# A change to a kernel

A Trainium2 kernel in raw Bass. Each change is traced through the code before it is run; then its result is given, and at the end why.

## The inputs

From the reference program:

~~~python
D_MODEL = 2048
BATCH = 1
SEQ = 512
DEPTH = 2
PLE_DIM = 256
HEAD_DIM = 128
NSA_HEADS = D_MODEL // 256
NSA_KV_GROUPS = 2
NSA_HPG = NSA_HEADS // NSA_KV_GROUPS
NSA_WIDTH = NSA_HEADS * HEAD_DIM
KV_W = NSA_KV_GROUPS * HEAD_DIM
CMP_LEN = 32
CMP_STRIDE = 16
SEL_BLOCK = 64
SEL_TOPK = 16
WINDOW = 512
Q_BLOCK = 128
HG_HEADS = D_MODEL // 256
HG_DK = 128
HG_DV = 128
HG_WIDTH = HG_HEADS * HG_DV
HG_CHUNK = 64
CONV_CH = D_MODEL
CONV_K = 31
N_EVEN = (DEPTH + 1) // 2
N_ODD = DEPTH // 2
DEEPNORM_ALPHA = (2.0 * DEPTH) ** 0.25
DEEPNORM_BETA = (8.0 * DEPTH) ** -0.25
LN_EPS = 1e-5
EVEN_SPLITS = (NSA_WIDTH, KV_W, KV_W, KV_W, KV_W, KV_W, KV_W, NSA_HEADS * 3, NSA_WIDTH,
               HG_HEADS * HG_DK, HG_HEADS * HG_DK, HG_WIDTH, HG_WIDTH)
EVEN_IN = sum(EVEN_SPLITS)
kernel_name = "hybrid_nsa_hgrn2_conformer_deepnorm"
_drawn_inputs = setup_inputs
def setup_inputs(seed: int = 0) -> dict:
    key = jax.random.key(seed)
    ks = jax.random.split(key, 24)
    def nrm(k, shape, scale):
        return jax.random.normal(k, shape, jnp.float32) * scale
    cw = CMP_LEN * HEAD_DIM
    return {
        'x': nrm(ks[0], (BATCH, SEQ, D_MODEL), 1.0),
        'p': nrm(ks[1], (DEPTH, BATCH, SEQ, PLE_DIM), 1.0),
        'ev_w_in': nrm(ks[2], (N_EVEN, D_MODEL, EVEN_IN), D_MODEL ** -0.5),
        'ev_cmp_pe_k': nrm(ks[3], (N_EVEN, CMP_LEN, HEAD_DIM), 0.1),
        'ev_cmp_w1_k': nrm(ks[4], (N_EVEN, cw, HEAD_DIM), cw ** -0.5),
        'ev_cmp_w2_k': nrm(ks[5], (N_EVEN, HEAD_DIM, HEAD_DIM), HEAD_DIM ** -0.5),
        'ev_cmp_pe_v': nrm(ks[6], (N_EVEN, CMP_LEN, HEAD_DIM), 0.1),
        'ev_cmp_w1_v': nrm(ks[7], (N_EVEN, cw, HEAD_DIM), cw ** -0.5),
        'ev_cmp_w2_v': nrm(ks[8], (N_EVEN, HEAD_DIM, HEAD_DIM), HEAD_DIM ** -0.5),
        'ev_hg_norm': 1.0 + nrm(ks[9], (N_EVEN, HG_WIDTH), 0.1),
        'hgrn_lb': nrm(ks[10], (N_EVEN, HG_HEADS * HG_DK), 1.0),
        'ev_w_out': nrm(ks[11], (N_EVEN, NSA_WIDTH + HG_WIDTH, D_MODEL),
                        (NSA_WIDTH + HG_WIDTH) ** -0.5 * DEEPNORM_BETA),
        'od_w_in': nrm(ks[12], (N_ODD, D_MODEL, 3 * CONV_CH), D_MODEL ** -0.5),
        'od_conv_w': nrm(ks[13], (N_ODD, CONV_K, CONV_CH), CONV_K ** -0.5),
        'od_conv_b': nrm(ks[14], (N_ODD, CONV_CH), 0.02),
        'od_ln_g': 1.0 + nrm(ks[15], (N_ODD, CONV_CH), 0.1),
        'od_ln_b': nrm(ks[16], (N_ODD, CONV_CH), 0.02),
        'od_w_out': nrm(ks[17], (N_ODD, CONV_CH, D_MODEL), CONV_CH ** -0.5 * DEEPNORM_BETA),
        'post_ln_g': 1.0 + nrm(ks[18], (DEPTH, D_MODEL), 0.1),
        'post_ln_b': nrm(ks[19], (DEPTH, D_MODEL), 0.02),
        'ple_w': nrm(ks[20], (DEPTH, PLE_DIM, D_MODEL), PLE_DIM ** -0.5),
        'ple_gate_w': nrm(ks[21], (DEPTH, D_MODEL, D_MODEL), D_MODEL ** -0.5),
    }
def setup_inputs(seed=0):
    import zlib
    import numpy as np
    out = dict(_drawn_inputs(seed))
    spreads = {}
    factors = {'ev_cmp_pe_k': 8.0,
     'ev_cmp_w1_k': 8.0,
     'ev_cmp_w2_k': 8.0,
     'ev_cmp_pe_v': 8.0,
     'ev_hg_norm': 4.736,
     'od_conv_b': 8.0,
     'od_ln_g': 3.973,
     'od_ln_b': 24.696}
    for name, (base, spread) in spreads.items():
        noise = np.random.default_rng([zlib.crc32(name.encode()), seed]).standard_normal(out[name].shape)
        drawn = base * np.exp(spread * noise) if base else spread * noise
        out[name] = __import__('jax').numpy.asarray(drawn.astype(out[name].dtype))
    for name, factor in factors.items():
        out[name] = (out[name] * factor).astype(out[name].dtype)
    return out
~~~

## The kernel

This version passes the check below. Parts that the changes do not touch are left out, as marked.

~~~python
import numpy as np
from contextlib import ExitStack
import concourse.bass as bass
from concourse import mybir
P = 128
T = 512
D = 2048
KC = D // P
NT = T // P
HEADS = 8
GROUPS = 2
HPG = HEADS // GROUPS
CMP_LEN, CMP_STRIDE = 32, 16
NCMP = T // CMP_STRIDE - 1
CONV_K = 31
# ... lines 16 to 32 stand in the diff
LEVELS = 8
HALF = P // 2
MASKS = P + len(HALVES) * HALF
C_LNG = 0
C_LNB = C_LNG + 32
C_CG = C_LNB + 32
# ... lines 39 to 51 left out
def constants():
# ... lines 53 to 58 left out
    tt = np.arange(NT)[None, :, None] * P + t[:, :, None]
# ... lines 60 to 63 left out
    masks[:, :P] = np.eye(P)
    s, u = np.arange(P)[:, None], np.arange(P)
    for e, half in enumerate(HALVES):
# ... lines 67 to 72 stand in the diff
    def n(self, off=0):
        return self.var * self.mul + (self.base + off) if self.mul else self.base + off
    def half(self, off=0):
        return self.var * (self.mul // 2) + (self.base // 2 + off) if self.mul else self.base // 2 + off
    def plus(self, k):
        return Idx(self.base + k, self.mul, self.var)
    @property
    def slot(self):
        return self.base % 2
def wait(eng, sem, value):
    if not isinstance(value, int) or value > 0:
        eng.wait_ge(sem, value)
def build(nc, xT, wall, w1, w2, pT, par_in, masks_in, out):
    F = mybir.dt.float32
    R = mybir.dt.float32r
# ... lines 88 to 92 left out
    with ExitStack() as ctx:
        def sb(name, shape, dt=F):
            return ctx.enter_context(nc.sbuf_tensor(name, shape, dt))
        sems = {}
        def S(name):
            if name not in sems:
                sems[name] = ctx.enter_context(nc.semaphore(name))
            return sems[name]
        w_raw = sb("w_raw", [P, 2, D])
        w_hi = sb("w_hi", [P, 2, D], R)
        w_lo = sb("w_lo", [P, 2, D], R)
        a_hi = sb("a_hi", [P, KC, T], R)
        a_lo = sb("a_lo", [P, KC, T], R)
        Y = sb("Y", [P, KC * T])
        Z = sb("Z", [P, KC * T])
        tmp = sb("tmp", [P, 2688])
        par = sb("par", [P, NPAR])
        msk = sb("msk", [P, MASKS], U8)
        ones = sb("ones", [P, P])
        p_hi = sb("p_hi", [P, PLE_K, T], R)
        p_lo = sb("p_lo", [P, PLE_K, T], R)
        bias = sb("bias", [P, T + NT * NCMP])
        kcT = sb("kcT", [P, GROUPS * NCMP])
        vc4 = sb("vc4", [P, GROUPS, P])
        gates = sb("gates", [P, 3 * HEADS, NT])
        mx = sb("mx", [P, 12])
        nmx = sb("nmx", [P, 12])
# ... lines 120 to 125 stand in the diff
            return par[:, ds(j + c, 1)] if not isinstance(j, int) else par[:, c + j:c + j + 1]
        def chunk(buf, j):
            return buf[:, ds(j * T, T)] if not isinstance(j, int) else buf[:, j * T:(j + 1) * T]
# ... lines 129 to 145 left out
        sq_h = rst_h = qg
# ... lines 147 to 149 left out
        AT = tmp[:, 4 * T:5 * T]
# ... lines 151 to 155 left out
        gT = tmp[0:3 * HEADS, 2 * T:3 * T]
        gel_k = tmp[:, 3 * T:3 * T + GROUPS * NCMP]
        gel_v = tmp[:, 3 * T + 64:3 * T + 64 + GROUPS * P]
# ... lines 159 to 167 stand in the diff
        conv_sg = tmp[:, 2 * UW + T:2 * UW + 2 * T]
        p_raw1 = Z[:, 14 * T:16 * T]
        POFF = (0, 128, 384, 768)
        TOFF = (0, 512, 1024, 896)
# ... lines 172 to 175 left out
        G = [pb("G0"), pb("G1")]
        X = [pb("X0"), pb("X1"), pb("X2")]
        TB = [pb("T0"), pb("T1"), pb("T2")]
        O = X[0]
        LEVEL_AT = ((X[1], 0), (X[2], 0), (X[2], 256), (TB[2], 0), (X[0], 0), (X[0], 256), (X[1], 0), (X[1], 256))
        LEVEL_BANK_DONE = (1, 3, 3, 4, 6, 6, 8, 8)
        SCORES = ((3, X[0], 0), (2, X[1], 0), (0, X[1], 3 * P), (1, X[2], 0))
        def drained(g):
            return S(f"bank_free{g.slot}"), g.half(1)
        def frees(ins, g):
# ... lines 186 to 191 stand in the diff
            return Idx(w.base - 6, w.mul, w.var)
        block = ctx.enter_context(nc.Block())
        @block.sync
        def _(sp):
            for n in range(4):
                at = slice(n * 4 * T, (n + 1) * 4 * T)
                sp.dma_start(Z[:, at], xT[:, at]).then_inc(S(f"x_landed{n}"), 16)
                if n < 2:
                    sp.dma_start(w_raw[:, n, :], wall[n]).then_inc(S(f"w_landed{n}"), 16)
            sp.wait_ge(S("w_split"), 1)
            sp.dma_start(w_raw[:, 0, :], wall[2]).then_inc(S("w_landed0"), 16)
# ... lines 203 to 208 left out
        def _(pool):
# ... lines 210 to 214 left out
            pool.wait_ge(S("p_split"), 1)
            pool.dma_start(p_raw0[:, 0:MASKS], masks_in).then_inc(S("msk_landed"), 16)
            for layer in range(2):
                for n in range(4):
# ... lines 219 to 224 stand in the diff
                    pool.dma_start(chunk(dst, j), chunk(Y, j)).then_inc(S(f"stored{layer}"), 16)
                if layer == 0:
                    pool.dma_start(p_raw1, pT[1]).then_inc(S("p1_landed"), 16)
                pool.wait_ge(S(f"stored{layer}"), 16 * KC)
        @block.tensor
        def _(pe):
            def mm(o, l, r, start=True, stop=True):
                return pe.matmul(o, l, r, start=start, stop=stop)
            def gemm(w, g, acts=None):
                pe.wait_ge(S("w_split"), w.n(1))
                wait(pe, S(f"bank_free{g.slot}"), g.half())
                o = G[g.slot][:, :]
                for k in range(KC):
                    if acts:
                        pe.wait_ge(S(acts), k + 1)
                    hi, lo = w_hi[:, w.slot, k * P:(k + 1) * P], w_lo[:, w.slot, k * P:(k + 1) * P]
                    mm(o, hi, a_hi[:, k, :], k == 0, False)
# ... lines 242 to 257 stand in the diff
                        at = (c * PLE_K + k) * P
                        hi, lo = w_hi[:, w.slot, at:at + P], w_lo[:, w.slot, at:at + P]
                        mm(o, hi, p_hi[:, k, :], k == 0, False)
                        mm(o, hi, p_lo[:, k, :], False, False)
                        last = mm(o, lo, p_hi[:, k, :], False, k == PLE_K - 1)
                    last.then_inc(S("gemm_done" if c == 7 else "ple_done"), 1)
# ... lines 264 to 266 left out
            for n in range(2):
                pe.wait_ge(S("w1k_landed" if n == 0 else "w1v_landed"), 16)
                pe.wait_ge(*drained(Idx(2 * n + 1)))
                for l in range(CMP_LEN):
                    last = mm(X[n][:, 0:GROUPS * NCMP], w1_sb[n][:, l * P:(l + 1) * P], blk[n][:, l, :],
# ... lines 272 to 277 left out
            for g in range(GROUPS):
                last = mm(TB[2][:, g * P:(g + 1) * P], gel_v[:, g * P:(g + 1) * P], w2_sb[:, P:2 * P])
# ... lines 280 to 282 left out
            for n in range(4):
# ... lines 284 to 286 left out
                for m in range(NT):
                    at = slice(m * P, (m + 1) * P)
                    last = pe.transpose(TB[n % 2][:, at], vT2[:, (n % 2) * T + m * P:(n % 2) * T + (m + 1) * P], ident)
# ... lines 290 to 347 left out
            def head(h, g, first=False):
# ... lines 349 to 395 left out
                for c in range(NT):
                    at = slice(c * P, (c + 1) * P)
                    last = pe.transpose(TB[0][:, at], viT[:, at], ident)
                last.then_inc(S("vi_turned"), 1)
                pe.wait_ge(S("kpT_ready"), h + 1)
                for c in range(NT):
                    at = slice(c * P, (c + 1) * P)
                    last = pe.transpose(TB[1][:, at], kpT[:, at], ident)
                last.then_inc(S("kp_turned"), 1)
# ... lines 405 to 410 left out
            head(0, 0, first=True)
            with pe.Fori(1, HPG) as h:
# ... lines 413 to 444 stand in the diff
            f = act.activation
            def split(w):
                act.wait_ge(*landed(w))
                if w.mul or w.base >= 2:
                    act.wait_ge(S("gemm_done"), w.n(-1))
                f(w_hi[:, w.slot, :], w_raw[:, w.slot, :], ACT.Copy).then_inc(S("w_hi"), 1)
            def high(j, sem):
                f(a_hi[:, j, :], chunk(Y, j), ACT.Copy).then_inc(S(sem), 1)
# ... lines 453 to 462 left out
            for i in range(1, 13):
# ... lines 464 to 474 left out
                if i == 6:
# ... lines 476 to 478 left out
                    src = X[1][:, 0:GROUPS * NCMP].rearrange("p (g n) -> p g n", g=GROUPS)
# ... lines 480 to 482 left out
            def prev_hz(h, hz):
                act.wait_ge(S("gemm_done"), hz.n(1))
                f(sg, G[hz.slot][:, :], ACT.Sigmoid).then_inc(S("sg_hz"), 1)
                act.wait_ge(S("vi_turned"), h)
                act.wait_ge(S("decay_q"), h)
                f(vi, TB[0][:, :], ACT.Copy).then_inc(S("vi_ready"), 1)
# ... lines 489 to 497 left out
            def head(h, first=False):
# ... lines 499 to 554 left out
                act.wait_ge(S("gemm_done"), w[4].n(1))
# ... lines 556 to 559 left out
                f(qg, gg, ACT.Exp).then_inc(S("decay_q"), 1)
                act.wait_ge(S("gap_k"), h + 1)
                f(kpT, kpT, ACT.Exp).then_inc(S("decay_k"), 1)
                for e in range(3, 7):
                    decay(e)
            head(0, first=True)
# ... lines 566 to 613 stand in the diff
                    frees(f(ln_sq[g.slot], G[g.slot][:, :], ACT.Sigmoid), g)
                w, g = W_GATE[layer], G_GATE[layer]
                for j in range(2):
                    split(Idx(w + j + 2))
                    gate(Idx(w + j), Idx(g + j), 0)
                with act.Fori(1, KC // 2 - 1) as i:
# ... lines 620 to 634 stand in the diff
                g = Idx(w.base - W_CONV + G_CONV, w.mul, w.var)
                act.wait_ge(S("gemm_done"), w.n(1))
                frees(f(chunk(Z, j), G[g.slot][:, :], ACT.Silu), g)
            def conv_slots(i, w, first=False):
                for k in range(6):
                    if not (first and k == 0):
                        split(w.plus(k + 1))
                    if k % 3 == 1:
                        b = w.plus(k - 1)
                        g = Idx(b.base - W_CONV + G_CONV, b.mul, b.var)
                        act.wait_ge(S("gemm_done"), b.n(1))
                        if k == 1 and not first:
                            act.wait_ge(*drained(Idx(g.base - 2, g.mul, g.var)))
                        if k == 4:
                            act.wait_ge(*drained(Idx(g.base - 2, g.mul, g.var)))
# ... lines 650 to 652 left out
                    if k == 0 and not first:
                        silu_z(w.plus(-1), i * 2 - 1)
# ... lines 655 to 672 stand in the diff
            tt, ts, stt = dve.tensor_tensor, dve.tensor_scalar, dve.scalar_tensor_tensor
            def split(w):
                dve.wait_ge(S("w_hi"), w.n(1))
                tt(w_lo[:, w.slot, :], w_raw[:, w.slot, :], w_hi[:, w.slot, :].bitcast(F), ALU.subtract).then_inc(S("w_split"), 1)
            def low(j, src, hi_sem, sem, n=None):
                dve.wait_ge(S(hi_sem), j + 1)
                tt(a_lo[:, j, :], src, a_hi[:, j, :].bitcast(F), ALU.subtract).then_inc(S(sem), 1)
            def p_low(raw, n):
                dve.wait_ge(S("p_hi"), n)
                tt(p_lo[:, :, :].rearrange("p k t -> p (k t)"), raw,
                   p_hi[:, :, :].rearrange("p k t -> p (k t)").bitcast(F), ALU.subtract).then_inc(S("p_split"), 1)
# ... lines 684 to 733 left out
            def prev_hz(h, hz):
                dve.wait_ge(S("kp_turned"), h)
                dve.tensor_copy(kp, TB[1][:, :]).then_inc(S("kp_ready"), 1)
                dve.wait_ge(S("sg_hz"), h)
                frees(tt(hz_s, G[hz.slot][:, :], sg, ALU.mult), hz)
# ... lines 739 to 755 left out
            def head(h, first=False):
# ... lines 757 to 899 left out
                tt(qg, qg, qq, ALU.mult).then_inc(S("q_decayed"), 1)
                dve.wait_ge(S("decay_k"), h + 1)
                tt(kpT, kpT, kk, ALU.mult).then_inc(S("kpT_ready"), 1)
# ... lines 903 to 906 left out
                for l in range(4, LEVELS):
                    take_level(l)
# ... lines 909 to 976 stand in the diff
                    dve.wait_ge(S("ple_gated"), n_gate)
                    tt(chunk(Y, j), chunk(Y, j), ln_sq[g.slot], ALU.add).then_inc(S(f"x_out{layer}"), 1)
                w, g = W_GATE[layer], G_GATE[layer]
                with dve.Fori(0, KC // 2 - 1) as i:
# ... lines 981 to 993 stand in the diff
            dve.wait_ge(S("history_set"), 2)
            dve.wait_ge(S("stored0"), 16 * KC)
            dve.wait_ge(S("x2_split"), KC)
            TAPS = (range(0, 11), range(11, 21), range(21, CONV_K))
            def taps(j, part, u):
                for n in TAPS[part]:
                    src = U[u][:, n:n + T]
                    cw = par[:, ds(j * CONV_K + (C_CW + n), 1)] if not isinstance(j, int) else pcol(C_CW + n, j * CONV_K)
                    acc = chunk(Y, j) if n % 2 == 0 else odd
                    if n == 0:
                        ts(acc, src, cw, pcol(C_CBIAS, j), ALU.mult, ALU.add).then_inc(S("tap"), 1)
                    elif n == 1:
                        ts(acc, src, cw, None, ALU.mult).then_inc(S("tap"), 1)
                    else:
                        dve.wait_ge(S("tap"), j * CONV_K + (n - 1))
                        stt(acc, src, cw, acc, op0=ALU.mult, op1=ALU.add).then_inc(S("tap"), 1)
                if part == 2:
# ... lines 1011 to 1018 stand in the diff
                dve.wait_ge(*drained(Idx(g.base - 1, g.mul, g.var)))
                frees(tt(U[u][:, CONV_K - 1:UW], G[g.slot][:, :], conv_sg, ALU.mult), g)
                dve.wait_ge(*drained(g))
# ... lines 1022 to 1029 left out
                        taps(i * 2, k - 2, 0)
                    if k < 2 and not first:
                        taps(i * 2 - 1, k + 1, 1)
# ... lines 1033 to 1051 stand in the diff
    return np.ascontiguousarray(a.reshape(-1, P, a.shape[-1]).transpose(1, 0, 2)).reshape(P, -1)
def tiles(w):
    n = w.shape[1] // P
    return w.reshape(KC, P, n, P).transpose(2, 1, 0, 3).reshape(n, P, D)
def kernel(x, p, ev_w_in, ev_cmp_pe_k, ev_cmp_w1_k, ev_cmp_w2_k, ev_cmp_pe_v, ev_cmp_w1_v, ev_cmp_w2_v, ev_hg_norm,
# ... lines 1057 to 1061 left out
    at, parts = 0, {}
# ... lines 1063 to 1065 left out
    kv = tiles(parts["kv"])
    kv = kv[[0, 1, 2, 3, 4, 5, 8, 9, 6, 7, 10, 11]]
    ng = tiles(np.concatenate([parts["ng"], np.zeros((D, P - 24), np.float32)], axis=1))
    heads = np.stack([tiles(parts[n]) for n in ("nq", "nz", "hf", "hq", "hi", "hz")], axis=1).reshape(-1, P, D)
    def ple(layer):
        w = np.asarray(ple_w)[layer].reshape(PLE_K, P, 2, 8, P)
        return w.transpose(2, 1, 3, 0, 4).reshape(2, P, D)
# ... lines 1073 to 1080 stand in the diff
    taps = np.asarray(od_conv_w)[0].reshape(CONV_K, KC, P).transpose(2, 1, 0).reshape(P, -1)
    par = np.concatenate([vec(post_ln_g), vec(post_ln_b), vec(od_ln_g), vec(od_ln_b), vec(od_conv_b), taps,
                          vec(ev_hg_norm), vec(hgrn_lb), np.asarray(ev_cmp_pe_k)[0].T, np.asarray(ev_cmp_pe_v)[0].T, cols], axis=1)
# ... lines 1084 to 1102 left out
~~~

## The check

Each version is built for the chip and then run in the instruction-level simulator with its race detector on. The run must end, and the outputs must be finite and agree with the reference within bounds. A version can fail by a data race, a semaphore race, a deadlock, NaN or inf, wrong values, a read of memory that it has not written, or a refusal by the build. The simulator fills memory that was never written with NaN and refuses most reads of bytes that still belong to an earlier tile.

## Change 1, to the kernel above

~~~diff
--- before.py
+++ after.py
@@ -16,17 +16,18 @@
 PLE_K = 2
 ALPHA = (2.0 * 2) ** 0.25
 EPS = 1e-5
+LAG = 6
 NEG = -1e30
 LN_FLOOR = 2.0 ** -63
 W_KV = 0
 W_HEAD = 13
-W_PLE = (61, 143)
-W_OUT = (63, 145)
+W_PLE = ((61, 78), (143, 160))
+W_OUT = (62, 144)
 W_GATE = (79, 161)
 W_CONV = 95
 W_TILES = 177
-G_PLE = (61, 157)
-G_OUT = (77, 173)
+G_PLE = ((61, 85), (157, 181))
+G_OUT = (69, 165)
 G_GATE = (93, 189)
 G_CONV = 109
 HALVES = (64, 32, 16, 8, 4, 2, 1)
@@ -67,6 +68,9 @@
         second = u[u % (2 * half) >= half]
         masks[:, P + e * HALF:P + (e + 1) * HALF] = (s // (2 * half) == second // (2 * half)) & (s % (2 * half) < half)
     return cols, masks
+LN_COUNTS = dict(
+    half_summed=8, shift_done=1, shift_ready=1, sums_set=3, centred=16, c_summed=15, squared=16, sq_summed=15, mean_sum=1,
+    var_sum=1, ln_step=6, var=1, ln_log=1, ln_guess=1, diag_d=1, diag_r=1, mean_spread=1, dev_spread=1, less_mean=16, normed=16)
 class Idx:
     def __init__(self, base, mul=0, var=0):
         self.base, self.mul, self.var = base, mul, var
@@ -120,6 +124,7 @@
         rsum = sb("rsum", [P, 12])
         rg = sb("rg", [P, 12])
         eglast = sb("eglast", [P, NT])
+        stat = sb("stat", [P, 5 * NT])
         lb = sb("lb", [P, 4, HEADS])
         ident = par[:, C_ID:C_ID + P]
         def pcol(c, j):
@@ -159,9 +164,11 @@
         w2_sb = tmp[:, 3 * T + 320:3 * T + 320 + 2 * P]
         w1_sb = [Y[:, 4096 * n:4096 * (n + 1)] for n in range(2)]
         ln_sq = [tmp[:, 0:T], tmp[:, T:2 * T]]
+        ln_shift = diag_d = tmp[:, 2 * T:3 * T]
+        ln_sqs = tmp[:, 3 * T:4 * T]
         ln_rst = tmp[:, 2 * T:3 * T]
         ln_v = tmp[:, 3 * T:4 * T]
-        ln_sum = tmp[:, 2108:2108 + T]
+        ln_sum = diag_r = tmp[:, 2108:2108 + T]
         UW = T + CONV_K - 1
         U = [tmp[:, n * UW:(n + 1) * UW] for n in range(2)]
         odd = tmp[:, 2 * UW:2 * UW + T]
@@ -186,6 +193,8 @@
             ins.then_inc(S(f"bank_free{g.slot}"), 1)
         def landed(w):
             return S(f"w_landed{w.slot}"), w.half(1) * 16
+        def after(name, layer, n):
+            return S(name), n + LN_COUNTS[name] * layer
         def head_tile(h, k):
             return Idx(W_HEAD + 6 * h + k) if isinstance(h, int) else Idx(W_HEAD + k, 6, h)
         def before(w):
@@ -219,6 +228,10 @@
                     pool.wait_ge(S(f"act_split{layer}"), 4 * (n + 1))
                     src = (xT, x2_dram)[layer][:, n * 4 * T:(n + 1) * 4 * T]
                     pool.dma_start(Y[:, n * 4 * T:(n + 1) * 4 * T], src).then_inc(S(f"res_landed{layer}_{n}"), 16)
+                for j in range(KC):
+                    pool.wait_ge(S(f"x1_hi{layer}"), j + 1)
+                    pool.tensor_tensor(a_lo[:, j, :], chunk(Y, j), a_hi[:, j, :].bitcast(F), ALU.subtract).then_inc(
+                        S(f"x1_split{layer}"), 1)
                 dst = (x2_dram, out)[layer]
                 with pool.Fori(0, KC) as j:
                     pool.wait_ge(S(f"x_out{layer}"), j + 1)
@@ -242,16 +255,37 @@
                     mm(o, hi, a_lo[:, k, :], False, False)
                     last = mm(o, lo, a_hi[:, k, :], False, k == KC - 1)
                 last.then_inc(S("gemm_done"), 1)
+            def gemm_pair(w, g, acts, between=None):
+                for k in range(KC + LAG):
+                    for n, kn in ((0, k), (1, k - LAG)):
+                        if not 0 <= kn < KC:
+                            continue
+                        wn, gn = Idx(w + n), Idx(g + n)
+                        if kn == 0:
+                            pe.wait_ge(S("w_split"), wn.n(1))
+                            pe.wait_ge(S(f"bank_free{gn.slot}"), gn.half())
+                        if n == 0:
+                            pe.wait_ge(S(acts), k + 1)
+                        o, at = G[gn.slot][:, :], slice(kn * P, (kn + 1) * P)
+                        hi, lo = w_hi[:, wn.slot, at], w_lo[:, wn.slot, at]
+                        mm(o, hi, a_hi[:, kn, :], kn == 0, False)
+                        mm(o, hi, a_lo[:, kn, :], False, False)
+                        last = mm(o, lo, a_hi[:, kn, :], False, kn == KC - 1)
+                        if kn == KC - 1:
+                            last.then_inc(S("gemm_done"), 1)
+                    if between and k in between:
+                        between[k]()
             def gemms(w, g, n):
                 with pe.Fori(0, n // 2) as i:
                     for k in range(2):
                         gemm(Idx(w + k, 2, i), Idx(g + k, 2, i))
-            def ple_pack(layer, u):
-                w = Idx(W_PLE[layer] + u)
-                pe.wait_ge(S("w_split"), w.n(1))
-                pe.wait_ge(S("p_split"), layer + 1)
-                for c in range(8):
-                    g = Idx(G_PLE[layer] + 8 * u + c)
+            def ple_pack(layer, u, cs=range(8)):
+                w = Idx(W_PLE[layer][u])
+                for c in cs:
+                    if c == 0:
+                        pe.wait_ge(S("w_split"), w.n(1))
+                        pe.wait_ge(S("p_split"), layer + 1)
+                    g = Idx(G_PLE[layer][u] + c)
                     pe.wait_ge(S(f"bank_free{g.slot}"), g.half())
                     o = G[g.slot][:, :]
                     for k in range(PLE_K):
@@ -413,32 +447,58 @@
                 head(h, 0)
             with pe.Fori(HPG, HEADS) as h:
                 head(h, 1)
-            ple_pack(0, 0)
+            ple_pack(0, 0, range(0, 4))
             state_sums(HEADS)
+            ple_pack(0, 0, range(4, 8))
             hgrn_out(HEADS)
-            ple_pack(0, 1)
-            pe.wait_ge(S("sq_ready"), HEADS)
-            mm(X[1][:, :], ones[:, :], sq_h).then_inc(S("ms_done"), 1)
-            def ln_stats(n):
-                pe.wait_ge(S("summed"), (n + 1) * KC)
+            def last_square():
+                pe.wait_ge(S("sq_ready"), HEADS)
+                mm(X[1][:, :], ones[:, :], sq_h).then_inc(S("ms_done"), 1)
+            def c_stats():
+                pe.wait_ge(S("summed"), KC)
                 mm(X[0][:, :], ones[:, :], ln_sum).then_inc(S("mean_done"), 1)
                 for j in range(KC):
-                    pe.wait_ge(S("ln_squared"), n * KC + j + 1)
+                    pe.wait_ge(S("ln_squared"), j + 1)
                     mm(X[2][:, :], ones[:, :], ln_sq[j % 2], j == 0, j == KC - 1).then_inc(S("ln_var"), 1)
-            def second_part(layer):
-                for w, g, acts in ((W_OUT, G_OUT, "act_split"), (W_GATE, G_GATE, "x1_split")):
-                    gemm(Idx(w[layer]), Idx(g[layer]), acts=f"{acts}{layer}")
-                    gemm(Idx(w[layer] + 1), Idx(g[layer] + 1))
-                    gemms(w[layer] + 2, g[layer] + 2, KC - 2)
-                    if w is W_OUT:
-                        ln_stats(2 * layer)
-            second_part(0)
-            gemm(Idx(W_CONV), Idx(G_CONV), acts="x2_split")
-            gemm(Idx(W_CONV + 1), Idx(G_CONV + 1))
+            def to_tokens(bank, a, b):
+                for m in range(NT):
+                    o, tokens = bank[:, m:m + 1], slice(m * P, (m + 1) * P)
+                    mm(o, a[:, tokens], ones[:, 0:1], True, False)
+                    last = mm(o, b[:, tokens], ones[:, 0:1], False, True)
+                return last
+            def second_part(layer, between=None):
+                w, g = W_OUT[layer], G_OUT[layer]
+                gemm_pair(w, g, f"act_split{layer}", between)
+                gemms(w + 2, g + 2, 6)
+                gemm(Idx(w + 8), Idx(g + 8))
+                pe.wait_ge(*after("half_summed", layer, KC // 2))
+                mm(X[0][:, :], ones[:, :], ln_sum).then_inc(S("shift_done"), 1)
+                gemms(w + 9, g + 9, 6)
+                gemm(Idx(w + 15), Idx(g + 15))
+                ple_pack(layer, 1, range(0, 1))
+                pe.wait_ge(*after("shift_ready", layer, 1))
+                pe.wait_ge(*after("c_summed", layer, KC - 1))
+                pe.wait_ge(*after("centred", layer, KC))
+                to_tokens(X[0], ln_sum, chunk(Y, KC - 1)).then_inc(S("mean_sum"), 1)
+                ple_pack(layer, 1, range(1, 2))
+                pe.wait_ge(*after("sq_summed", layer, KC - 1))
+                pe.wait_ge(*after("squared", layer, KC))
+                to_tokens(TB[0], ln_sqs, ln_sq[(KC - 1) % 2]).then_inc(S("var_sum"), 1)
+                ple_pack(layer, 1, range(2, 4))
+                pe.wait_ge(*after("diag_d", layer, 1))
+                mm(X[1][:, :], ones[:, :], diag_d).then_inc(S("mean_spread"), 1)
+                ple_pack(layer, 1, range(4, 7))
+                pe.wait_ge(*after("diag_r", layer, 1))
+                mm(X[2][:, :], ones[:, :], diag_r).then_inc(S("dev_spread"), 1)
+                ple_pack(layer, 1, range(7, 8))
+                w, g = W_GATE[layer], G_GATE[layer]
+                gemm_pair(w, g, f"x1_split{layer}")
+                gemms(w + 2, g + 2, KC - 2)
+            second_part(0, {2: last_square})
+            gemm_pair(W_CONV, G_CONV, "x2_split")
             gemms(W_CONV + 2, G_CONV + 2, 3 * KC - 2)
-            ln_stats(1)
+            c_stats()
             ple_pack(1, 0)
-            ple_pack(1, 1)
             second_part(1)
         @block.scalar
         def _(act):
@@ -566,48 +626,82 @@
             with act.Fori(1, HEADS) as h:
                 head(h)
             def ple_out(layer, u, c):
-                g = Idx(G_PLE[layer] + 8 * u + c)
+                g = Idx(G_PLE[layer][u] + c)
                 if c == 7:
-                    act.wait_ge(S("gemm_done"), W_PLE[layer] + u + 1)
+                    act.wait_ge(S("gemm_done"), W_PLE[layer][u] + 1)
                 else:
                     act.wait_ge(S("ple_done"), 14 * layer + 7 * u + c + 1)
                 frees(f(chunk(Z, 8 * u + c), G[g.slot][:, :], ACT.Copy), g)
-            split(Idx(W_PLE[0] + 1))
-            prev_hz(HEADS, Idx(W_PLE[0] - 1))
-            for c in range(8):
+            split(Idx(W_OUT[0]))
+            prev_hz(HEADS, Idx(W_PLE[0][0] - 1))
+            for c in range(4):
                 ple_out(0, 0, c)
                 high(c, "act_hi0")
-            split(Idx(W_PLE[0] + 2))
+            for c in range(4, 8):
+                ple_out(0, 0, c)
+                high(c, "act_hi0")
+            split(Idx(W_OUT[0] + 1))
             prev_square(HEADS)
-            for c in range(8):
-                ple_out(0, 1, c)
-                if c < 7:
-                    high(8 + c, "act_hi0")
-            def ln_stats(n):
+            for c in range(8, KC - 1):
+                high(c, "act_hi0")
+            def c_stats():
                 for j in range(KC):
-                    act.wait_ge(S("centred"), n * KC + j + 1)
-                    wait(act, S("ln_var"), n * KC + j - 1 if j >= 2 or n else 0)
+                    act.wait_ge(S("conv_centred"), j + 1)
+                    wait(act, S("ln_var"), j - 1)
                     f(ln_sq[j % 2], chunk(Y, j), ACT.Square).then_inc(S("ln_squared"), 1)
-                act.wait_ge(S("ln_v"), n + 1)
-                f(ln_rst, ln_v, ACT.Ln).then_inc(S("ln_log"), 1)
-                act.wait_ge(S("ln_log"), n + 1)
-                f(ln_rst, ln_rst, ACT.Exp, scale=-0.5).then_inc(S("ln_guess"), 1)
+                act.wait_ge(S("ln_v"), 1)
+                f(ln_rst, ln_v, ACT.Ln).then_inc(S("conv_ln_log"), 1)
+                act.wait_ge(S("conv_ln_log"), 1)
+                f(ln_rst, ln_rst, ACT.Exp, scale=-0.5).then_inc(S("conv_ln_guess"), 1)
             def second_part(layer):
                 w, g = W_OUT[layer], G_OUT[layer]
-                split(Idx(w + 1))
                 if layer == 0:
                     prev_rms(HEADS)
                     act.wait_ge(S("y_hgrn"), HEADS)
                     high(KC - 1, "act_hi0")
-                with act.Fori(0, KC // 2) as i:
+                def square(c, slot, again=True):
+                    act.wait_ge(*after("centred", layer, c + 1))
+                    if again:
+                        act.wait_ge(*after("sq_summed", layer, c - 1))
+                    f(ln_sq[slot], chunk(Y, c), ACT.Square).then_inc(S("squared"), 1)
+                with act.Fori(0, KC // 4) as i:
                     for k in range(2):
                         split(Idx(w + 2 + k, 2, i))
-                ln_stats(2 * layer)
+                split(Idx(w + 10))
+                for c in range(3):
+                    square(c, c % 2, c >= 2)
+                with act.Fori(0, 3) as i:
+                    for k in range(2):
+                        split(Idx(w + 11 + k, 2, i))
+                        for n in range(2):
+                            square(i * 4 + (3 + 2 * k + n), (1 + n) % 2)
+                split(Idx(w + 17))
+                square(KC - 1, (KC - 1) % 2)
+                ple_out(layer, 1, 0)
+                ple_out(layer, 1, 1)
+                var, dev = stat[:, 2 * NT:3 * NT], stat[:, 3 * NT:4 * NT]
+                act.wait_ge(*after("var", layer, 1))
+                f(dev, var, ACT.Ln).then_inc(S("ln_log"), 1)
+                act.wait_ge(*after("ln_log", layer, 1))
+                f(dev, dev, ACT.Exp, scale=-0.5).then_inc(S("ln_guess"), 1)
+                def x1_high(j):
+                    act.wait_ge(S(f"x1_ready{layer}"), j + 1)
+                    high(j, f"x1_hi{layer}")
+                for c in range(2, 6):
+                    ple_out(layer, 1, c)
                 for j in range(KC):
-                    act.wait_ge(S("normed"), 2 * layer * KC + j + 1)
-                    f(chunk(Y, j), chunk(Y, j), ACT.Identity, bias=pcol(C_LNB + KC * layer, j)).then_inc(S("x1_ready"), 1)
-                    act.wait_ge(S("x1_ready"), layer * KC + j + 1)
-                    high(j, f"x1_hi{layer}")
+                    if j == 0:
+                        ple_out(layer, 1, 6)
+                    if j == 1:
+                        ple_out(layer, 1, 7)
+                    if j == 2:
+                        split(Idx(w + 18))
+                    act.wait_ge(*after("normed", layer, j + 1))
+                    f(chunk(Y, j), chunk(Y, j), ACT.Identity, scale=pcol(C_LNG + KC * layer, j),
+                      bias=pcol(C_LNB + KC * layer, j)).then_inc(S(f"x1_ready{layer}"), 1)
+                    if j:
+                        x1_high(j - 1)
+                x1_high(KC - 1)
                 def gate(w, g, n_out):
                     act.wait_ge(S("gemm_done"), w.n(1))
                     wait(act, S(f"x_out{layer}"), n_out)
@@ -620,15 +714,22 @@
                     for k in range(2):
                         split(Idx(w + 2 + k, 2, i))
                         gate(Idx(w + k, 2, i), Idx(g + k, 2, i), i * 2 + (k - 1))
-                for j in range(KC - 2, KC):
-                    if w + j + 2 < W_TILES:
-                        split(Idx(w + j + 2))
-                    gate(Idx(w + j), Idx(g + j), j - 1)
+                gate_end = W_GATE[layer] + KC
+                if gate_end < W_TILES:
+                    split(Idx(gate_end))
+                gate(Idx(gate_end - 2), Idx(g + KC - 2), KC - 3)
+                if layer == 0:
+                    act.wait_ge(S("gemm_done"), W_CONV)
+                    for j in range(3):
+                        act.wait_ge(S("x_out0"), j + 1)
+                        high(j, "x2_hi")
+                gate(Idx(gate_end - 1), Idx(g + KC - 1), KC - 2)
             second_part(0)
-            act.wait_ge(S("gemm_done"), W_CONV)
-            for j in range(KC):
+            for j in range(3, KC):
                 act.wait_ge(S("x_out0"), j + 1)
                 high(j, "x2_hi")
+                if j == 8:
+                    split(Idx(W_CONV + 1))
             act.wait_ge(S("p1_landed"), 16)
             f(p_hi[:, :, :].rearrange("p k t -> p (k t)"), p_raw1, ACT.Copy).then_inc(S("p_hi"), 1)
             def silu_z(w, j):
@@ -655,18 +756,19 @@
             conv_slots(0, Idx(W_CONV), first=True)
             with act.Fori(1, KC // 2) as i:
                 conv_slots(i, Idx(W_CONV, 6, i))
-            split(Idx(W_PLE[1] + 1))
+            split(Idx(W_OUT[1]))
             act.wait_ge(S("p_split"), 2)
-            silu_z(Idx(W_PLE[1] - 1), KC - 1)
-            ln_stats(1)
+            silu_z(Idx(W_PLE[1][0] - 1), KC - 1)
+            c_stats()
             for j in range(KC):
-                if j == 8:
-                    split(Idx(W_PLE[1] + 2))
-                act.wait_ge(S("normed"), KC + j + 1)
+                act.wait_ge(S("conv_normed"), j + 1)
                 f(chunk(Y, j), chunk(Y, j), ACT.Silu, bias=pcol(C_CB, j)).then_inc(S("silu_c"), 1)
                 act.wait_ge(S("gated"), j + 1)
                 high(j, "act_hi1")
-                ple_out(1, j // 8, j % 8)
+                if j < 8:
+                    ple_out(1, 0, j)
+                if j == 8:
+                    split(Idx(W_OUT[1] + 1))
             second_part(1)
         @block.vector
         def _(dve):
@@ -909,68 +1011,124 @@
             head(0, first=True)
             with dve.Fori(1, HEADS) as h:
                 head(h)
-            split(Idx(W_PLE[0] + 1))
-            prev_hz(HEADS, Idx(W_PLE[0] - 1))
-            for c in range(8):
+            split(Idx(W_OUT[0]))
+            prev_hz(HEADS, Idx(W_PLE[0][0] - 1))
+            for c in range(4):
                 low(c, chunk(Y, c), "act_hi0", "act_split0")
-            split(Idx(W_PLE[0] + 2))
             prev_state(HEADS)
+            for c in range(4, 8):
+                low(c, chunk(Y, c), "act_hi0", "act_split0")
+            split(Idx(W_OUT[0] + 1))
             for c in range(8, KC - 1):
                 low(c, chunk(Y, c), "act_hi0", "act_split0")
-            def sum_tokens(j, src):
-                if isinstance(j, int) and j == 0:
-                    dve.tensor_copy(ln_sum, src).then_inc(S("summed"), 1)
-                else:
-                    tt(ln_sum, ln_sum, src, ALU.add).then_inc(S("summed"), 1)
-            def ln_stats(n):
-                dve.wait_ge(S("mean_done"), n + 1)
+            def c_stats():
+                dve.wait_ge(S("mean_done"), 1)
                 ts(ln_v, X[0][:, :], 1.0 / D, None, ALU.mult).then_inc(S("mean_ready"), 1)
-                dve.wait_ge(S("mean_ready"), n + 1)
+                dve.wait_ge(S("mean_ready"), 1)
                 for j in range(KC):
-                    tt(chunk(Y, j), chunk(Y, j), ln_v, ALU.subtract).then_inc(S("centred"), 1)
-                dve.wait_ge(S("ln_var"), (n + 1) * KC)
-                dve.wait_ge(S("centred"), (n + 1) * KC)
+                    tt(chunk(Y, j), chunk(Y, j), ln_v, ALU.subtract).then_inc(S("conv_centred"), 1)
+                dve.wait_ge(S("ln_var"), KC)
+                dve.wait_ge(S("conv_centred"), KC)
                 ts(ln_v, X[2][:, :], 1.0 / D, EPS, ALU.mult, ALU.add).then_inc(S("ln_v"), 1)
-                dve.wait_ge(S("ln_guess"), n + 1)
+                dve.wait_ge(S("conv_ln_guess"), 1)
                 tt(ln_sum, ln_rst, ln_rst, ALU.mult).then_inc(S("newton"), 1)
-                dve.wait_ge(S("newton"), 4 * n + 1)
+                dve.wait_ge(S("newton"), 1)
                 tt(ln_sum, ln_sum, ln_v, ALU.mult).then_inc(S("newton"), 1)
-                dve.wait_ge(S("newton"), 4 * n + 2)
+                dve.wait_ge(S("newton"), 2)
                 ts(ln_sum, ln_sum, -0.5, 1.5, ALU.mult, ALU.add).then_inc(S("newton"), 1)
-                dve.wait_ge(S("newton"), 4 * n + 3)
+                dve.wait_ge(S("newton"), 3)
                 tt(ln_rst, ln_rst, ln_sum, ALU.mult).then_inc(S("newton"), 1)
-                dve.wait_ge(S("newton"), 4 * n + 4)
-            def norm(j, c_gain):
-                stt(chunk(Y, j), chunk(Y, j), pcol(c_gain, j), ln_rst, op0=ALU.mult, op1=ALU.mult).then_inc(S("normed"), 1)
+                dve.wait_ge(S("newton"), 4)
             def second_part(layer):
                 w, g = W_OUT[layer], G_OUT[layer]
-                def out_chunk(w, g, j, n_before):
+                def out_chunk(w, g, j):
                     dve.wait_ge(S("gemm_done"), w.n(1))
                     frees(stt(chunk(Y, j), chunk(Y, j), ALPHA, G[g.slot][:, :], op0=ALU.mult, op1=ALU.add), g)
-                    dve.wait_ge(*drained(g))
-                    wait(dve, S("summed"), n_before)
-                    sum_tokens(j, chunk(Y, j))
-                split(Idx(w + 1))
                 if layer == 0:
                     prev_ms(HEADS)
                     prev_y(HEADS)
                     low(KC - 1, chunk(Y, KC - 1), "act_hi0", "act_split0")
+                dve.memset(ln_sum, 0.0).then_inc(S("sums_set"), 1)
+                dve.wait_ge(*after("sums_set", layer, 1))
                 for n in range(4):
                     dve.wait_ge(S(f"res_landed{layer}_{n}"), 16)
-                s0 = 2 * layer * KC
-                for j in range(2):
-                    split(Idx(w + j + 2))
-                    out_chunk(Idx(w + j), Idx(g + j), j, s0 + j)
-                with dve.Fori(1, KC // 2) as i:
+                with dve.Fori(0, KC // 4) as i:
                     for k in range(2):
                         split(Idx(w + 2 + k, 2, i))
-                        out_chunk(Idx(w + k, 2, i), Idx(g + k, 2, i), i * 2 + k, i * 2 + (s0 + k))
-                ln_stats(2 * layer)
+                        out_chunk(Idx(w + k, 2, i), Idx(g + k, 2, i), i * 2 + k)
+                        dve.wait_ge(*drained(Idx(g + k, 2, i)))
+                        if k:
+                            dve.wait_ge(*after("half_summed", layer, i * 2 + 1))
+                        tt(ln_sum, ln_sum, chunk(Y, i * 2 + k), ALU.add).then_inc(S("half_summed"), 1)
+                def centre(cs, slot, others):
+                    for c in cs:
+                        tt(chunk(Y, c), chunk(Y, c), ln_shift, ALU.subtract).then_inc(S("centred"), 1)
+                    for n, c in enumerate(cs):
+                        dve.wait_ge(*after("centred", layer, c + 1))
+                        if others or n:
+                            dve.wait_ge(*after("c_summed", layer, c))
+                        tt(ln_sum, ln_sum, chunk(Y, c), ALU.add).then_inc(S("c_summed"), 1)
+                    for n, c in enumerate(cs):
+                        dve.wait_ge(*after("squared", layer, c + 1))
+                        if others or n:
+                            dve.wait_ge(*after("sq_summed", layer, c))
+                        tt(ln_sqs, ln_sqs, ln_sq[(slot + n) % 2], ALU.add).then_inc(S("sq_summed"), 1)
+                split(Idx(w + 10))
+                out_chunk(Idx(w + 8), Idx(g + 8), 8)
+                dve.wait_ge(*after("shift_done", layer, 1))
+                ts(ln_shift, X[0][:, :], 2.0 / D, None, ALU.mult).then_inc(S("shift_ready"), 1)
+                dve.memset(ln_sum, 0.0).then_inc(S("sums_set"), 1)
+                dve.memset(ln_sqs, 0.0).then_inc(S("sums_set"), 1)
+                dve.wait_ge(*after("shift_ready", layer, 1))
+                dve.wait_ge(*after("sums_set", layer, 3))
+                centre(range(3), 0, False)
+                with dve.Fori(0, 3) as i:
+                    for k in range(2):
+                        split(Idx(w + 11 + k, 2, i))
+                        out_chunk(Idx(w + 9 + k, 2, i), Idx(g + 9 + k, 2, i), i * 2 + (9 + k))
+                        dve.wait_ge(*drained(Idx(g + 9 + k, 2, i)))
+                        centre([i * 4 + (3 + 2 * k), i * 4 + (4 + 2 * k)], 1, True)
+                out_chunk(Idx(w + 15), Idx(g + 15), KC - 1)
+                dve.wait_ge(*drained(Idx(g + 15)))
+                tt(chunk(Y, KC - 1), chunk(Y, KC - 1), ln_shift, ALU.subtract).then_inc(S("centred"), 1)
+                mean, off, var, dev, rr = [stat[:, n * NT:(n + 1) * NT] for n in range(5)]
+                def spread(dst, src):
+                    return tt(dst.rearrange("p (c t) -> p c t", c=NT), ident.unsqueeze(1).broadcast_to([P, NT, P]),
+                              src.unsqueeze(2).broadcast_to([P, NT, P]), ALU.mult)
+                step = S("ln_step")
+                dve.wait_ge(*after("mean_sum", layer, 1))
+                ts(mean, X[0][:, 0:NT], 1.0 / D, None, ALU.mult).then_inc(step, 1)
+                dve.wait_ge(*after("ln_step", layer, 1))
+                stt(off, mean, -1.0, mean, op0=ALU.mult, op1=ALU.mult).then_inc(step, 1)
+                dve.wait_ge(*after("ln_step", layer, 2))
+                ts(off, off, EPS, None, ALU.add).then_inc(step, 1)
+                dve.wait_ge(*after("ln_step", layer, 3))
+                dve.wait_ge(*after("var_sum", layer, 1))
+                stt(var, TB[0][:, 0:NT], 1.0 / D, off, op0=ALU.mult, op1=ALU.add).then_inc(S("var"), 1)
+                dve.wait_ge(*after("centred", layer, KC))
+                spread(diag_d, mean).then_inc(S("diag_d"), 1)
+                split(Idx(w + 17))
+                dve.wait_ge(*after("ln_guess", layer, 1))
+                stt(rr, dev, -0.5, dev, op0=ALU.mult, op1=ALU.mult).then_inc(step, 1)
+                dve.wait_ge(*after("ln_step", layer, 4))
+                dve.wait_ge(*after("var", layer, 1))
+                tt(rr, rr, var, ALU.mult).then_inc(step, 1)
+                dve.wait_ge(*after("ln_step", layer, 5))
+                stt(dev, rr, 1.5, dev, op0=ALU.add, op1=ALU.mult).then_inc(step, 1)
+                dve.wait_ge(*after("ln_step", layer, 6))
+                spread(diag_r, dev).then_inc(S("diag_r"), 1)
+                def minus_mean(j):
+                    tt(chunk(Y, j), chunk(Y, j), X[1][:, :], ALU.subtract).then_inc(S("less_mean"), 1)
+                dve.wait_ge(*after("mean_spread", layer, 1))
+                minus_mean(0)
+                dve.wait_ge(*after("dev_spread", layer, 1))
                 for j in range(KC):
-                    norm(j, C_LNG + KC * layer)
-                    if j:
-                        low(j - 1, chunk(Y, j - 1), f"x1_hi{layer}", f"x1_split{layer}")
-                low(KC - 1, chunk(Y, KC - 1), f"x1_hi{layer}", f"x1_split{layer}")
+                    if j + 1 < KC:
+                        minus_mean(j + 1)
+                    dve.wait_ge(*after("less_mean", layer, j + 1))
+                    tt(chunk(Y, j), chunk(Y, j), X[2][:, :], ALU.mult).then_inc(S("normed"), 1)
+                    if j == 4:
+                        split(Idx(w + 18))
                 def gate(g, j, n_gate):
                     dve.wait_ge(*drained(g))
                     tt(ln_sq[g.slot], ln_sq[g.slot], chunk(Z, j), ALU.mult).then_inc(S("ple_gated"), 1)
@@ -981,13 +1139,18 @@
                     for k in range(2):
                         split(Idx(w + 2 + k, 2, i))
                         gate(Idx(g + k, 2, i), i * 2 + k, i * 2 + (layer * KC + k + 1))
-                for j in range(KC - 2, KC):
-                    if w + j + 2 < W_TILES:
-                        split(Idx(w + j + 2))
-                    gate(Idx(g + j), j, layer * KC + j + 1)
+                if w + KC < W_TILES:
+                    split(Idx(w + KC))
+                gate(Idx(g + KC - 2), KC - 2, layer * KC + KC - 1)
+                if layer == 0:
+                    for j in range(3):
+                        low(j, chunk(Y, j), "x2_hi", "x2_split")
+                gate(Idx(g + KC - 1), KC - 1, layer * KC + KC)
             second_part(0)
-            for j in range(KC):
+            for j in range(3, KC):
                 low(j, chunk(Y, j), "x2_hi", "x2_split")
+                if j == 8:
+                    split(Idx(W_CONV + 1))
             p_low(p_raw1, 2)
             for n in range(2):
                 dve.memset(U[n][:, 0:CONV_K - 1], 0.0).then_inc(S("history_set"), 1)
@@ -1011,8 +1174,11 @@
                     dve.wait_ge(S("tap"), j * CONV_K + CONV_K)
                     tt(chunk(Y, j), chunk(Y, j), odd, ALU.add).then_inc(S("conv_done"), 1)
                     dve.wait_ge(S("conv_done"), j + 1)
-                    wait(dve, S("summed"), j + KC)
-                    sum_tokens(j, chunk(Y, j))
+                    if isinstance(j, int) and j == 0:
+                        dve.tensor_copy(ln_sum, chunk(Y, j)).then_inc(S("summed"), 1)
+                    else:
+                        dve.wait_ge(S("summed"), j)
+                        tt(ln_sum, ln_sum, chunk(Y, j), ALU.add).then_inc(S("summed"), 1)
             def glu(w, u):
                 g = Idx(w.base - W_CONV + G_CONV, w.mul, w.var)
                 dve.wait_ge(S("gemm_done"), w.n(1))
@@ -1033,19 +1199,19 @@
             conv_slots(0, Idx(W_CONV), first=True)
             with dve.Fori(1, KC // 2) as i:
                 conv_slots(i, Idx(W_CONV, 6, i))
-            split(Idx(W_PLE[1] + 1))
+            split(Idx(W_OUT[1]))
             taps(KC - 1, 1, 1)
             taps(KC - 1, 2, 1)
-            ln_stats(1)
+            c_stats()
             for j in range(KC + 1):
                 if j < KC:
-                    norm(j, C_CG)
+                    stt(chunk(Y, j), chunk(Y, j), pcol(C_CG, j), ln_rst, op0=ALU.mult, op1=ALU.mult).then_inc(S("conv_normed"), 1)
                     dve.wait_ge(S("silu_c"), j + 1)
                     tt(chunk(Y, j), chunk(Y, j), chunk(Z, j), ALU.mult).then_inc(S("gated"), 1)
                 if j:
                     low(j - 1, chunk(Y, j - 1), "act_hi1", "act_split1")
                 if j == 8:
-                    split(Idx(W_PLE[1] + 2))
+                    split(Idx(W_OUT[1] + 1))
             second_part(1)
     return nc
 def chunks(a):
@@ -1073,8 +1239,9 @@
     a, b, z = [tiles(w) for w in np.split(np.asarray(od_w_in)[0], 3, axis=1)]
     conv = np.stack([b, a, z], axis=1).reshape(-1, P, D)
     gate = np.asarray(ple_gate_w)
-    wall = np.concatenate([kv, ng, heads, ple(0), tiles(np.asarray(ev_w_out)[0]), tiles(gate[0]), conv,
-                           ple(1), tiles(np.asarray(od_w_out)[0]), tiles(gate[1])])
+    out_w = [tiles(np.asarray(w)[0]) for w in (ev_w_out, od_w_out)]
+    second = [np.concatenate([ple(n)[:1], out_w[n], ple(n)[1:], tiles(gate[n])]) for n in range(2)]
+    wall = np.concatenate([kv, ng, heads, second[0], conv, second[1]])
     def vec(v):
         return np.asarray(v).reshape(-1, P).T
     cols, masks = constants()
~~~

### Trace

1. Hunks in order.
- Constants: `LAG`; `W_PLE` pairs, `W_OUT` 62/144, `G_PLE` pairs, `G_OUT` 69/165.
- `LN_COUNTS` and `after`: per-layer semaphore offsets.
- `stat` [128, 20]; aliases `ln_shift`/`diag_d` at tmp 1024:1536, `ln_sqs` at 1536:2048, `diag_r` = `ln_sum` at 2108:2620.
- Pool: writes `a_lo` for x1.
- PE: `gemm_pair`, partial `ple_pack`, `to_tokens`, new `second_part`; banks X[0], X[1], X[2], TB[0].
- ACT: split order, squares, `x1_high`, early x2 highs.
- DVE: half sum, shift, centring, token statistics, `spread`; early x2 lows; `summed` now for the convolution only.
- Host: `wall` reordered.

2. Do the tile and bank numbers agree with `wall`? `second[0]` is one PLE tile (61), 16 output tiles (62..77), one PLE tile (78), then gates from 79. Convolution fills 95..142, PLE 143, output 144..159, PLE 160, gates 161..176. Bank uses: 61..68, 69..84, 85..92, 93..108, 109..156, 157..164, 165..180, 181..188, 189. Everything is contiguous and each constant fits.

3. Are all tiles split once, in order, on ACT and DVE? ACT: 62, 63, loop 64..71, 72, loop `w + 11 + k` 73..78, 79, 80 at `j == 2`, 81, 82, loop 83..94, then `gate_end` 95, and 96 in the x2 loop. DVE: 62, 63, 64..71, 72, 73..78, 79, 80 at `j == 4`, loop 81..94, 95, 96. The two sequences match. In layer 1, `gate_end` 177 is not below `W_TILES`, so nothing extra is split.

4. Does the end of the heads block? PE runs PLE c=0..3, `state_sums`, then c=4..7. DVE's `prev_hz` precedes `low(0..3)`, and ACT's `prev_hz` precedes `ple_out`, so the inputs those supply to the state matmuls come first. ACT `split(63)` needs `gemm_done` 62, which c=7 gives. The body of `state_sums` is left out.

5. `gemm_pair(62, 69)`: at k=0 it waits `w_split` 63 and `bank_free1` 34; g=1..67 odd gives 34. At k=6 it waits `w_split` 64 and `bank_free0` 35; g=0..68 even gives 35. At k=2 `last_square` waits `sq_ready`, fed by `prev_square` after split(63), independent of this pair. Chunk 15 needs `ms_done`, already issued at k=2. Tile 62 finishes at k=15, tile 63 at k=21, so `gemm_done` counts stay in tile order. Two open groups lie in different banks.

6. The first `memset(ln_sum)` in layer 0 overlaps `AT` (2048:2560). Could PE still read it? DVE has passed `low(15)`, whose `act_hi0` 16 follows `y_hgrn`, itself behind `ms_done`. The Trainium skill's TensorE page has matmuls complete in program order, so `hgrn_out` is finished.

7. Half sum on DVE: `if k: dve.wait_ge(*after("half_summed", layer, i * 2 + 1))`. With k=0 and i=1 the add reads `ln_sum`, written by trip 0's k=1 add, with no direct wait. Is this an unordered read after write? Between them DVE issues split and `out_chunk`, then waits `drained(Idx(g + k, 2, i))`, at g=71 `bank_free1` 36. That increment comes from the `out_chunk` issued after the old add. The skill's VectorE page warns that same-engine reads need a wait; here there is a wait on a later instruction of a strict FIFO engine. The kernel's other counts, such as `centred` c+1 with three in flight, also need in-order completion. The order holds on that basis; it is the thinnest one so far.

8. Shift: PE issues tile 70, waits `half_summed` 8 (chunk 7 is tile 69), and writes X[0]. DVE scales by 2/D, right for 1024 features. Both memsets come after `shift_done`, so PE has read `ln_sum`; `sums_set` 3 is awaited.

9. Squares by hand. ACT c=0,1,2 use slots 0,1,0; c=2 waits `sq_summed` 1. DVE sums 0 then 1, then waits `squared` 3; no cycle. Loop i=0,k=0: c=3 slot 1 waits `sq_summed` 2, c=4 slot 0 waits 3; DVE reads slots 1,0. Middle i=1,k=0: c=7,8, after `out_chunk(11)`; chunk 8 (g=77) is covered by the earlier `bank_free1` wait for g=79. Last i=2,k=1: c=13,14 after `drained` 83. Then c=15 slot 1 waits `sq_summed` 14. Increments per layer: centred 3+12+1=16, c_summed 15, sq_summed 15, ln_step 6. The table agrees.

10. Interleaved PLE: c=0 (g=85) needs 83 freed by chunk 14; c=1 needs 84 from chunk 15. c=2,3 need ACT `ple_out` 0,1, which follow square 15 and precede the `var` wait. `var_sum` is issued before c=2. c=4..6 need `ple_out` 2..4, after Exp. `diag_r` needs `ln_guess`, already behind ACT. c=7 needs `ple_out` 5, and ACT's split(80) waits `gemm_done` 79 from c=7. DVE's split(80) at j=4 follows ACT's j=2. This closes without a cycle.

11. Token sums: `to_tokens` sums `ln_sum` (c 0..14) and chunk 15 into column m. Each start clears bits but not data, and every two-matmul group ends before the next, so columns survive. `var` is sumsq/D − mean² + EPS; `rr` and `dev` form a correct Newton step. `spread` puts mean[t, c] on the diagonal, and ones times it gives column c*128+t on every partition: right shape and order. DVE takes one PSUM input each time.

12. Aliases: `diag_d` overwrites `ln_shift` after `centred` 16; `diag_r` overwrites `ln_sum` after `mean_sum`. `minus_mean` changes Y after PE and ACT have read it. `stat` slices are all written before reading.

13. Pool: `tensor_tensor` with SBUF operands only, after `x1_hi`, which follows `x1_ready`. Old `a_lo` readers ended with `gemm_done` 78. Y is rewritten in `gate` only after gate matmuls that waited `x1_split` 16. Consecutive Pool instructions touch different chunks.

14. Early x2: ACT waits `gemm_done` 95 before `high`, and `x_out0` 3 is reachable since DVE's gates 0..2 are long issued. DVE's `low` precedes gate 15, ACT's gate 15 follows highs 0..2; no circle. The n_out values are 13 and 14, as the two `ln_sq` slots require. PE at k=6 waits `w_split` 97, given after `low(8)`, which does not need PE.

15. Layer 1: split(144) waits tile 142, split(145) waits c=7 of 143 and comes after ACT's eight `ple_out`. `summed` totals 16 in the convolution. Renamed `conv_*` semaphores have both sides renamed. Shared `bank_free` increments from ACT and DVE stay ordered, since PE refills a slot only after its previous free.

16. Weighing: no printed line fails. The riskiest access is the k=0 add into `ln_sum`, closed by `dve.wait_ge(*drained(Idx(g + k, 2, i)))` on a later instruction of the same queue. If the detector did not accept that order, a data race would be the first failure. Left-out head buffers and the broadcast operands are the other residue. The forecast is a pass.

Verdict before the run: it passes the check (chance of passing: 82 in 100).

### Result

The version passed the check.

## Why change 1 passed

A near version failed with a data race:

~~~text
PsumBankConflict: PSUM bank conflict (core 0): DVE READ(X0) and the earlier PE WRITE(X0) both use PSUM bank 2, partitions 0-31, and nothing orders them: the earlier instruction is PE instruction #4602 and engine DVE is only synchronized with PE instructions through #4590.
Prior Instruction I-2851 :  PE Matmult out=[dt.float32@X0_set+6:[[512, 128], [1, 1]]] in=[dt.float32@ones_set:[[128, 128], [1, 1]], dt.float32@tmp_set+768:[[2688, 128], [1, 128]]] start_tensor_calc=False stop_tensor_calc=True tile_size=(128, 128) tile_position=(0, 0) 
[cut]
~~~

From that version to this one (the hunks that bear on the fault; one other is left out):

~~~diff
--- before.py
+++ after.py
@@ -461,7 +461,7 @@
                     pe.wait_ge(S("ln_squared"), j + 1)
                     mm(X[2][:, :], ones[:, :], ln_sq[j % 2], j == 0, j == KC - 1).then_inc(S("ln_var"), 1)
-            def to_tokens(at, a, b):
+            def to_tokens(bank, a, b):
                 for m in range(NT):
-                    o, tokens = X[0][:, at + m:at + m + 1], slice(m * P, (m + 1) * P)
+                    o, tokens = bank[:, m:m + 1], slice(m * P, (m + 1) * P)
                     mm(o, a[:, tokens], ones[:, 0:1], True, False)
                     last = mm(o, b[:, tokens], ones[:, 0:1], False, True)
@@ -480,9 +480,9 @@
                 pe.wait_ge(*after("c_summed", layer, KC - 1))
                 pe.wait_ge(*after("centred", layer, KC))
-                to_tokens(0, ln_sum, chunk(Y, KC - 1)).then_inc(S("mean_sum"), 1)
+                to_tokens(X[0], ln_sum, chunk(Y, KC - 1)).then_inc(S("mean_sum"), 1)
                 ple_pack(layer, 1, range(1, 2))
                 pe.wait_ge(*after("sq_summed", layer, KC - 1))
                 pe.wait_ge(*after("squared", layer, KC))
-                to_tokens(NT, ln_sqs, ln_sq[(KC - 1) % 2]).then_inc(S("var_sum"), 1)
+                to_tokens(TB[0], ln_sqs, ln_sq[(KC - 1) % 2]).then_inc(S("var_sum"), 1)
                 ple_pack(layer, 1, range(2, 4))
                 pe.wait_ge(*after("diag_d", layer, 1))
@@ -1105,5 +1105,5 @@
                 dve.wait_ge(*after("ln_step", layer, 3))
                 dve.wait_ge(*after("var_sum", layer, 1))
-                stt(var, X[0][:, NT:2 * NT], 1.0 / D, off, op0=ALU.mult, op1=ALU.add).then_inc(S("var"), 1)
+                stt(var, TB[0][:, 0:NT], 1.0 / D, off, op0=ALU.mult, op1=ALU.add).then_inc(S("var"), 1)
                 dve.wait_ge(*after("centred", layer, KC))
                 spread(diag_d, mean).then_inc(S("diag_d"), 1)
~~~

The place most easily broken is the token statistics. After `mean_sum`, PE goes on to the variance sums while DVE is still free to run `ts(mean, X[0][:, 0:NT], 1.0 / D, ...)`. PE's waits there, `sq_summed` and `squared`, do not wait for that read.

The line that keeps it right is `to_tokens(TB[0], ln_sqs, ln_sq[(KC - 1) % 2])`. The variance columns go to another PSUM tile, and `stt(var, TB[0][:, 0:NT], ...)` reads them after `var_sum`.

The near version put both sums in X[0], the variance sums at columns `NT` onward. Its message shows a PE write at X0+6 with input tmp+768: column NT+2, slot 1 of `ln_sq`, so m = 2, second matmul. DVE was synchronized through #4590. Six matmuls of `ple_pack(layer, 1, range(1, 2))` plus six of `to_tokens` give #4602, so #4590 is likely the `mean_sum` matmul and the DVE read likely the mean read; the message does not print that read's line.

Disjoint columns did not help. The message judges by bank and partitions, and the Trainium skill's PSUM page likewise says a different address in the same bank and quadrant still collides.

TB[0]'s last earlier ACT reader, the `osb` copy in `prev_square`, comes before the squares whose count PE awaits.

The trace in hindsight. The forecast was right, but its reasons miss the deciding point. Step 11 asks whether neighbouring columns keep their data and bits ("so columns survive"); no step asks whether DVE's mean read can meet PE's variance writes in one bank. Step 16 ranks the `ln_sum` add as riskiest, while the near run broke at X[0].

Recounted: 3+12+1 = 16 `centred`, 15 `sq_summed`, 6 `ln_step`, and `bank_free1` 36 for g=71 all hold.

Steps 4, 5 and 6 lean on left-out bodies (`state_sums`, `prev_square`, `prev_y`). The pass settles step 7's doubt for the checker: the order through a later instruction's increment was accepted. It shows nothing about the chip.

To carry over. When a change lets PE write a second small result while another engine may still read the first, check that the two lie in different PSUM banks or quadrants or that PE waits for the read; disjoint columns of one bank and quadrant are not enough.
